# A change to a kernel

A Trainium2 kernel in Tile. Each change is traced through the code before it is run; then its result is given, and at the end why.

## The inputs

From the reference program:

~~~python
D_MODEL = 1024
BATCH = 1
SEQ = 256
DEPTH = 2
N_A = DEPTH // 2
N_B = DEPTH - N_A
H_A = 4
DK_A = D_MODEL // H_A
DV_A = 2 * DK_A
WIDTH_A = H_A * DV_A
CHUNK = 128
ROPE_BASE_A = 10000.0
H_B = 16
QK_NOPE = 128
QK_ROPE = 64
V_HEAD = 128
Q_LORA = 768
KV_LORA = 512
WIDTH_B = H_B * V_HEAD
Q_BLOCK = 128
ROPE_BASE_B = 10000.0
IN_A = H_A * DK_A * 2 + WIDTH_A + WIDTH_A
IN_B = Q_LORA + WIDTH_B
DEEPNORM_ALPHA = (2.0 * DEPTH) ** 0.25
DEEPNORM_BETA = (8.0 * DEPTH) ** -0.25
DEPTH_2 = 1
CHUNK_2 = 64
D_RNN = 1024
RNN_BLOCKS = 16
RNN_BLOCK_DIM = D_RNN // RNN_BLOCKS
CONV_WIDTH = 4
LRU_C = 8.0
N_HEADS = 16
N_KV_HEADS = 4
HEAD_DIM = 64
D_ATTN = N_HEADS * HEAD_DIM
D_KV = N_KV_HEADS * HEAD_DIM
IDX_HEADS = 8
IDX_DIM = 64
TOPK_MAX = 256
D_FF = 4 * D_MODEL
N_BRANCHES = 2
EPS = 1e-6
SPLITS = (D_RNN, D_RNN, D_ATTN, D_KV, D_KV, IDX_HEADS * IDX_DIM, IDX_DIM, IDX_HEADS, N_BRANCHES * D_MODEL)
_drawn_inputs = setup_inputs
def setup_inputs(seed=0):
    out = dict(first_inputs(seed))
    for name, value in second_inputs(seed + 1).items():
        if name != "x":
            out[name + "_2"] = value
    return out
def setup_inputs(seed=0):
    import zlib
    import numpy as np
    out = dict(_drawn_inputs(seed))
    spreads = {}
    factors = {'b_q_norm': 8.0,
     'kv_norm': 8.0,
     'norm1_w_2': 3.254,
     'rg_ba_2': 8.0,
     'rg_bx_2': 8.0,
     'q_norm_w_2': 8.0,
     'k_norm_w_2': 8.0,
     'idx_k_norm_w_2': 4.378,
     'gate_b_2': 8.0,
     'norm2_w_2': 3.208}
    for name, (base, spread) in spreads.items():
        noise = np.random.default_rng([zlib.crc32(name.encode()), seed]).standard_normal(out[name].shape)
        drawn = base * np.exp(spread * noise) if base else spread * noise
        out[name] = __import__('jax').numpy.asarray(drawn.astype(out[name].dtype))
    for name, factor in factors.items():
        out[name] = (out[name] * factor).astype(out[name].dtype)
    return out
~~~

## The kernel

This version passes the check below. Parts that the changes do not touch are left out, as marked.

~~~python
import numpy as np
import concourse.bass as bass
import concourse.tile as tile
from concourse import mybir
F32 = mybir.dt.float32
F32R = mybir.dt.float32r
BF16 = mybir.dt.bfloat16
AF = mybir.ActivationFunctionType
ALU = mybir.AluOpType
AX = mybir.AxisListType
P = 128
S = 256
D = 1024
ALPHA = 4.0 ** 0.25
NEG = -1.0e30
GONE = -3.0e38
RAW_BUFS = 4
W_BUFS = 8
AHEAD = 7
T2_BUFS = 13
LAG_A = 7
LAG_B = 6
LAG_C = 6
DEFER_S = 2
DEFER_O = 4
DEC_AT = 3
ON_DVE = {}
WARM = 8
OPENING = ((0, 1), (1, 1), (2, 2), (4, 2), (6, 2))
STEPS = ("w0 w1 b x0 x1 x2 x3 g0 z0 g1 x4 a z1 g2 x5 a z2 g3 x6 a z3 g4 x7 a z4 g5 a z5 g6 a z6 g7 a "
         "G00 z7 r a G01 a G10 G11 O00 O01 O10 O11").split()
A_ORDER = [("av", "ag", "aq", "ak")] + [("aq", "ak", "av", "ag")] * 3
def ar(a, b):
    return np.arange(a, b)
def head_pairs():
    return [(8 * (p // 4) + p % 4, 8 * (p // 4) + 4 + p % 4) for p in range(8)]
def plan():
    L = []
    def add(name, arr, k0, nk, cols):
        L.append((name, arr, k0, nk, np.asarray(cols)))
    for h in range(4):
        for nm in A_ORDER[h]:
# ... lines 43 to 46 left out
            else:
                o = h * 512 + (4096 if nm == "ag" else 2048)
                first = nm == "av" and h == 0
                for k0, nk in OPENING if first else ((0, 2), (2, 2), (4, 2), (6, 2)):
                    if first:
                        add("x", "xT", k0, nk, ar(0, 256))
                    add(nm, "a_in", k0, nk, ar(o, o + 512))
    for k in range(16):
        add("ao", "a_out", k, 1, ar(0, 1024))
# ... lines 56 to 61 left out
    for g in range(4):
        for pr in range(2):
            h0 = 4 * g + 2 * pr
            add("bqr", "uq", 0, 6, np.concatenate(
                [ar(hh * 192 + 128, hh * 192 + 192) for hh in (h0, h0 + 1)]))
        for pr in range(2):
            h0 = 4 * g + 2 * pr
            for hh in (h0, h0 + 1):
                add("bqn", "uq", 0, 6, ar(hh * 192, hh * 192 + 128))
# ... lines 71 to 90 left out
    for c in range(2):
        cols = np.concatenate([ar(oq + h * 64, oq + h * 64 + 64) for pr in prs[4 * c:4 * c + 4] for h in pr])
        for j in range(4):
            add("cq", "c_in", 2 * j, 2, cols)
# ... lines 95 to 109 left out
    def ff_in(g):
        if g == 0:
            for j in range(4):
                add("fi", "ff_in", 2 * j, 2, ar(0, 512))
        else:
            for m in ff_group(g):
                add("fi", "ff_in", 0, 8, ar(m * 128, m * 128 + 128))
# ... lines 117 to 123 left out
NFG = 15
def ff_group(g):
    return range(4) if g == 0 else range(2 * g + 2, 2 * g + 4)
ROWS = [("lng0", 1024), ("lnb0", 1024), ("qn", 768), ("kvn", 512), ("lng1", 1024), ("lnb1", 1024),
        ("norm1", 1024), ("idxn", 64), ("qkn", 128), ("gb00", 512), ("gb10", 512), ("gb01", 512),
        ("gb11", 512), ("norm2", 1024)]
NTA = 512 + 1024
NTB = 512 + 384
NTC = 384
ROW_IDX = sum(r[1] for r in ROWS[:7])
HALF = (slice(0, 64), slice(64, 128))
CT = ((0, slice(0, 128)), (1, slice(128, 384)))
class Piece:
    def __init__(self, h, l, nk, n):
        self.h = h[:, :nk * n].rearrange("p (k n) -> p k n", k=nk)
        self.l = l[:, :nk * n].rearrange("p (k n) -> p k n", k=nk)
        self.nk = nk
        self.n = n
def body(ctx, nc, tc, wpk, tabs, cols, rows, wab, xtok, out, start="A", stop="C"):
    PS = bass.MemoryType.PSUM
    big = ctx.enter_context(tc.tile_pool(name="big", bufs=1))
    t2p = ctx.enter_context(tc.tile_pool(name="t2p", bufs=T2_BUFS))
    rowp = ctx.enter_context(tc.tile_pool(name="rowp", bufs=6))
    smp = ctx.enter_context(tc.tile_pool(name="smp", bufs=12))
    rawp = ctx.enter_context(tc.tile_pool(name="rawp", bufs=RAW_BUFS))
    wp = ctx.enter_context(tc.tile_pool(name="wp", bufs=W_BUFS))
    accp = ctx.enter_context(tc.tile_pool(name="accp", bufs=4, space=PS))
    trp = ctx.enter_context(tc.tile_pool(name="trp", bufs=2, space=PS))
    attp = ctx.enter_context(tc.tile_pool(name="attp", bufs=2, space=PS))
    dma = nc.sync.dma_start
    V = nc.vector
    A = nc.scalar
    G = nc.gpsimd
    mm = nc.tensor.matmul
    def acc():
        return accp.tile([P, 512], F32, tag="acc", name="acc")
    def tr():
        return trp.tile([P, 512], F32, tag="tr", name="tr")
    def att():
        return attp.tile([P, 512], F32, tag="att", name="att")
    def t2():
        return t2p.tile([P, 512], F32, tag="t2", name="t2")
    def t2r():
        return t2p.tile([P, 512], F32R, tag="t2", name="t2r")
    def sm():
        return smp.tile([P, 16], F32, tag="sm", name="sm")
    def urgent(fn, *args):
        with tc.high_priority():
            fn(*args)
    def transpose(dst, src):
        nc.tensor.transpose(dst, src, ident)
    pieces = plan()
    first = 0
    if start != "A":
        mark = {"B": "bql", "C": "ci0"}[start]
        first = next(i for i, p in enumerate(pieces) if p[0] == mark)
    offs = np.concatenate([[0], np.cumsum([p[3] * len(p[4]) for p in pieces])]) * P
    ready = []
    state = {"fetch": first, "take": first}
    spare = {}
    for name in ("ao", "bo"):
        i0 = next(i for i, p in enumerate(pieces) if p[0] == name)
        spare[i0 + 9] = "s4"
        spare[i0 + 10] = "s5"
    def split(h, l, src, copy=None):
        (copy or A.copy)(h, src)
        V.tensor_sub(l, src, h.bitcast(F32))
    def fetch():
        i = state["fetch"]
        state["fetch"] += 1
        name, _, k0, nk, cs = pieces[i]
        w = nk * len(cs)
        if i < 2 * len(OPENING) and w <= 512:
            raw = t2()
        else:
            raw = rawp.tile([P, 1024], F32, tag="raw", name="raw")
        dma(raw[:, :w], wpk[int(offs[i]):int(offs[i + 1])].rearrange("(p c) -> p c", p=P))
        if name == "x":
            d = slice(k0 * 256, k0 * 256 + w)
            split(xTh[:, d], xTl[:, d], raw[:, :w])
            ready.append((name, None))
            return
        if i in spare:
            hl = big.tile([P, 2048], F32R, tag=spare[i], name="whl")
        else:
            hl = wp.tile([P, 2048], F32R, tag="whl", name="whl")
        split(hl[:, :w], hl[:, 1024:1024 + w], raw[:, :w], V.tensor_copy if i % 6 in ON_DVE.get(name, ()) else None)
        ready.append((name, Piece(hl[:, :1024], hl[:, 1024:], nk, len(cs))))
        state["last"] = hl[:, 1024:1025].bitcast(F32)
    later = []
    def defer(n, fn):
        later.append([n, fn])
    def settle():
        while later:
            later.pop(0)[1]()
    def take(name):
        for item in later:
            item[0] -= 1
        while later and later[0][0] <= 0:
            later.pop(0)[1]()
        while state["fetch"] < min(state["take"] + 1 + AHEAD, len(pieces)):
            fetch()
        state["take"] += 1
        got, pc = ready.pop(0)
        assert got == name, (got, name)
        return pc
    def mm3(ps, ah, al, bh, bl, st, sp):
        mm(ps, lhsT=ah, rhs=bh, start=st, stop=False)
        mm(ps, lhsT=ah, rhs=bl, start=False, stop=False)
        mm(ps, lhsT=al, rhs=bh, start=False, stop=sp)
    def ftile(ps, pc, off, act):
        ah, al = act
        for k in range(pc.nk):
            w = slice(off, off + 128)
            mm3(ps, pc.h[:, k, w], pc.l[:, k, w], ah[:, k], al[:, k], k == 0, k == pc.nk - 1)
    def tpart(ps, pc, act, t, k0, first, last):
        ah, al = act
        tk = slice(t * 128, t * 128 + 128)
        for k in range(pc.nk):
            mm3(ps, ah[:, k0 + k, tk], al[:, k0 + k, tk], pc.h[:, k], pc.l[:, k],
                first and k == 0, last and k == pc.nk - 1)
    def tgemm(name, npieces, act, before=None):
        ps = [None, None]
        k0 = 0
        for i in range(npieces):
            if before:
                before(i)
            pc = take(name)
            for t in range(2):
                if i == 0:
                    ps[t] = acc()
                tpart(ps[t][:, :pc.n], pc, act, t, k0, i == 0, i == npieces - 1)
            k0 += pc.nk
        return ps
    def tfirst(groups, act, done):
        held = [[take(name) for _ in range(n)] for name, n in groups]
        for t in range(2):
            for gi, pcs in enumerate(held):
                ps = acc()
                for i, pc in enumerate(pcs):
                    tpart(ps[:, :pc.n], pc, act, t, i * pc.nk, i == 0, i == len(pcs) - 1)
                done(gi, t, ps)
    def proj(name, nk, act, lag, done):
        ah, al = act
        pcs = {}
        ps = {}
        for i in range(nk + lag):
            if i < nk:
                pcs[i] = take(name)
            for t, k in ((0, i), (1, i - lag)):
                if not 0 <= k < nk:
                    continue
                if k == 0:
                    ps[t] = [acc(), acc()]
                tk = slice(t * 128, t * 128 + 128)
                pc = pcs[k]
                for n in range(2):
                    c = slice(n * 512, n * 512 + 512)
                    mm3(ps[t][n], ah[:, k, tk], al[:, k, tk], pc.h[:, 0, c], pc.l[:, 0, c],
                        k == 0, k == nk - 1)
                if k == nk - 1:
                    urgent(done, t, ps[t])
    def transposed(src, k0, n, dst, t, scale=None):
        for g in range(0, n, 4):
            c = min(4, n - g)
            ps = tr()
            for i in range(c):
                transpose(ps[:, i * 128:i * 128 + 128], src[:, (g + i) * 128:(g + i + 1) * 128])
            sl = (slice(None), slice(k0 + g, k0 + g + c), slice(t * 128, t * 128 + 128))
            v = ps[:, :c * 128].rearrange("p (k n) -> p k n", k=c)
            h, l = dst[0][sl], dst[1][sl]
            if scale is None:
                split(h, l, v)
            else:
                A.activation(out=h, in_=v, func=AF.Copy, scale=scale)
                V.scalar_tensor_tensor(l, v, scale, h.bitcast(F32), op0=ALU.mult, op1=ALU.subtract)
    def stacked(src, dst, n):
        v = dst.rearrange("p (j k n) -> p j k n", j=2, k=n)
        for j in range(2):
            own, other = HALF[j], HALF[1 - j]
            A.copy(v[own, j], src[own])
            V.tensor_sub(v[other, j], src[own], v[own, j].bitcast(F32))
    def parts(st, j, i):
        n = st.shape[1] // 2
        return st[:, j * n + i * 128:j * n + i * 128 + 128]
    def half_product(ps, st, j, bh, bl, first=True):
        mm(ps, lhsT=st, rhs=bh, start=first, stop=False)
        mm(ps, lhsT=st[HALF[j]], rhs=bl[HALF[j]], start=False, stop=True)
    def rsqrt(dst, src, n, mul, add):
        tmp = sm()
        V.tensor_scalar(tmp[:, :n], src, mul, add, op0=ALU.mult, op1=ALU.add)
        G.tensor_tensor(dst, tmp[:, :n], mhalf[:, :n], op=ALU.pow)
    def load(dst, src):
        if "last" in state:
            V.tensor_copy(dst[:, 0:1], state["last"])
        dma(dst, src)
    def row(name):
        i = [r[0] for r in ROWS].index(name)
        o = sum(r[1] for r in ROWS[:i])
        w = ROWS[i][1]
        got = []
        for c in range(0, w, 512):
            n = min(512, w - c)
            r = rowp.tile([P, 512], F32, tag="row", name="row")
            load(r[:, :n], rows[:, o + c:o + c + n])
            got.append(r[:, :n])
        return got
    def hilo(tag, kt, parts=2):
        t = big.tile([P, parts * kt * 256], F32R, tag=tag, name=tag)
        v = t.rearrange("p (a k n) -> p a k n", a=parts, k=kt)
        return [v[:, i] for i in range(parts)]
    def flat(tag, n):
        return big.tile([P, n], F32, tag=tag, name=tag)
    def wide(ap, m):
        return ap.unsqueeze(1).to_broadcast([P, m, ap.shape[1]])
    ident = flat("ident", 128)
    tiny = flat("tiny", 160)
    mhalf = tiny[:, 0:16]
    V.memset(mhalf, -0.5)
    wz = big.tile([P, 512], BF16, tag="rowk", name="wz")
    V.memset(wz, 0.0)
    warm = acc()
    for _ in range(WARM):
        mm(warm, lhsT=wz[:, 0:128], rhs=wz, start=True, stop=True)
    if start == "A":
        xt = big.tile([P, 4096], F32R, tag="s0", name="s0")
        xTh, xTl = xt[:, :2048], xt[:, 2048:]
        xT = [v.rearrange("p (k n) -> p k n", k=8) for v in (xTh, xTl)]
        tab = flat("tab", NTA)
        cosA = tab[:, 0:256]
        sinA = tab[:, 256:512]
        decA = tab[:, 512:1536].rearrange("p (h n) -> p h n", h=4)
        oT = hilo("s1", 16, 1) + hilo("s2", 16, 1)
        def ropeA(name):
            ps = acc().rearrange("p (m n) -> p m n", m=2)
            for m in range(2):
                ftile(ps[:, m], take(name), 0, xT)
            a = t2().rearrange("p (m n) -> p m n", m=2)
            b = t2().rearrange("p (m n) -> p m n", m=2)
            r = t2().rearrange("p (m n) -> p m n", m=2)
# ... lines 364 to 370 left out
        def decayed(h, q, k):
            st = att()
            for kk in range(2):
                mm(st[:, 0:256], lhsT=k[:, kk, 0:128], rhs=q[:, kk, :], start=kk == 0, stop=kk == 1)
            for kk in range(2):
                mm(st[:, 256:384], lhsT=k[:, kk, 128:256], rhs=q[:, kk, 128:256],
                   start=kk == 0, stop=kk == 1)
            pt = t2()
            V.tensor_mul(pt[:, 0:256], st[:, 0:256], decA[:, h])
            V.tensor_mul(pt[:, 256:384], st[:, 256:384], decA[:, h, 0:128])
            hd[h]["pt"] = [t2r(), t2r()]
            split(*(p[:, :384] for p in hd[h]["pt"]), pt[:, :384])
        def retained(h):
            (ph, pl), v, us = (hd[h][n] for n in ("pt", "v", "us"))
            for t in range(2):
                o = att()
                for i in range(t + 1):
                    c = slice((t + i) * 128, (t + i) * 128 + 128)
                    mm3(o, ph[:, c], pl[:, c], *v[i], i == 0, i == t)
                s = sm()
# ... lines 391 to 396 left out
        def tables(i):
            if i == 0:
                load(tab[:, :512], tabs[:, 128:640])
            if i == DEC_AT:
                load(tab[:, 512:], tabs[:, 640:128 + NTA])
                load(ident, tabs[:, 0:128])
        hd = {}
        for h in range(4):
            d = hd[h] = {}
            for part in A_ORDER[h]:
# ... lines 407 to 411 left out
                elif part == "av":
                    vps = tgemm("av", 4 if h else len(OPENING), xT, None if h else (lambda i: take("x")))
                    d["v"] = [[t2r(), t2r()] for _ in range(2)]
                    for t in range(2):
                        split(*d["v"][t], vps[t])
                else:
                    gps = tgemm("ag", 4, xT, tables if h == 0 else None)
# ... lines 419 to 424 left out
            defer(DEFER_O, lambda h=h: retained(h))
    xs = flat("xs", 2048).rearrange("p (t n) -> p t n", t=2)
    def normal(xin, t, ps):
        z = [t2(), t2()]
        s = sm()
        for n in range(2):
            V.scalar_tensor_tensor(z[n], xin[n], ALPHA, ps[n], op0=ALU.mult, op1=ALU.add, accum_out=s[:, n:n + 1])
        nm, rs = s[:, 4:5], s[:, 6:7]
        V.tensor_scalar(nm, s[:, 0:1], s[:, 1:2], -1.0 / 1024.0, op0=ALU.add, op1=ALU.mult)
        junk = t2()
        for n in range(2):
            A.activation(out=junk, in_=z[n], func=AF.Square, bias=nm, accum_out=s[:, 2 + n:3 + n])
        return z, nm, rs, s
    def inverse(rs, s):
        V.tensor_scalar(s[:, 5:6], s[:, 2:3], s[:, 3:4], 1024.0 * 1e-5, op0=ALU.add, op1=ALU.add)
        G.tensor_tensor(rs, s[:, 5:6], mhalf[:, 0:1], op=ALU.pow)
    def times(rowt, c):
        for r in rowt:
            G.tensor_scalar(r, r, c, None, op0=ALU.mult)
    def halves(x, t):
        return [x[:, t, 0:512], x[:, t, 512:1024]]
    def finish():
        for t in range(2):
            dma(out[t * 128:t * 128 + 128, :], xs[:, t])
# ... lines 449 to 453 left out
        def norm0(t, ps):
            z, nm, rs, s = normal(halves(xs, t), t, ps)
            zg = [t2(), t2()]
            for n in range(2):
                V.scalar_tensor_tensor(zg[n], z[n], nm, g[n], op0=ALU.add, op1=ALU.mult)
            inverse(rs, s)
            for n, x in enumerate(halves(xs, t)):
                V.scalar_tensor_tensor(x, zg[n], rs, b[n], op0=ALU.mult, op1=ALU.add)
                transposed(x, 4 * n, 4, x1T, t)
# ... lines 463 to 465 left out
    else:
        dma(ident, tabs[:, 0:128])
        dma(xs, xtok)
        if start == "B":
            x1T = hilo("s0", 8)
            for t in range(2):
                transposed(xs[:, t], 0, 8, x1T, t)
    pcol = flat("pcol", 80)
    load(pcol, cols)
    cw = pcol[:, 0:32].rearrange("p (m j) -> p m j", m=8)
# ... lines 476 to 482 left out
    A.activation(out=e, in_=lam, func=AF.Abs)
    A.activation(out=e, in_=e, func=AF.Exp, scale=-1.0)
    V.tensor_scalar(q, e, 2.0, None, op0=ALU.add)
# ... lines 486 to 494 left out
    V.scalar_tensor_tensor(spl, ser, 2.0, spl, op0=ALU.mult, op1=ALU.add)
    V.tensor_scalar(spl2, spl, -8.0, None, op0=ALU.mult)
    V.tensor_scalar(spln, spl, 4.0, None, op0=ALU.mult)
    V.tensor_scalar(spl, spl, -4.0, None, op0=ALU.mult)
    if start in "AB":
        tab = flat("tab", NTA)
        load(tab[:, :NTB], tabs[:, 128 + NTA:128 + NTA + NTB])
        cosB = tab[:, 0:256]
        sinB = tab[:, 256:512]
        maskB = tab[:, 512:896]
        qT = hilo("s4", 6)
        latT = hilo("s5", 4)
        def rmsn(ps, w, dst, t):
            s = sm()
            y = t2()
            A.activation(out=y, in_=ps, func=AF.Square, accum_out=s[:, 0:1])
            rsqrt(s[:, 2:3], s[:, 0:1], 1, 1.0 / 512.0, 1e-6)
            V.scalar_tensor_tensor(y, ps, s[:, 2:3], w, op0=ALU.mult, op1=ALU.mult)
            transposed(y, 0, 4, dst, t)
# ... lines 514 to 530 left out
                V.tensor_add(s[:, 0:1], s[:, 0:1], s[:, 1:2])
                rsqrt(sq[:, t:t + 1], s[:, 0:1], 1, 192.0 / 768.0, 192e-6)
        tfirst([("bql", 4), ("bql", 4)], x1T, ql_done)
        w2 = row("kvn")
        ps = tgemm("blat", 4, x1T)
        with tc.high_priority():
            for t in range(2):
                rmsn(ps[t], w2[0], latT, t)
        def ropeB(ps, m, dst):
            n = m * 256
            rot = t2()
            for i in range(4):
                a, b = 32 * i, 32 * (i ^ 1)
                A.copy(rot[a:a + 32, :n], ps[b:b + 32, :n])
            q = t2()
            V.tensor_mul(q[:, :n].rearrange("p (m n) -> p m n", m=m), ps[:, :n].rearrange("p (m n) -> p m n", m=m),
                         wide(cosB, m))
            r3 = rot[:, :n].rearrange("p (m n) -> p m n", m=m)
            V.tensor_mul(r3, r3, wide(sinB, m))
            V.tensor_add(dst, q[:, :n], rot[:, :n])
        kr = flat("rowk", 256)
        ps = acc()
        ftile(ps[:, :256], take("bkr"), 0, x1T)
        ropeB(ps, 1, kr)
        krs = big.tile([P, 512], F32R, tag="khl", name="krs")
        krh, krl = krs[:, 0:256], krs[:, 256:512]
        split(krh, krl, kr)
        oT = hilo("s1", 16, 1) + hilo("s2", 16, 1)
        def head(j, qn, qhl, qr, qs, pr, kn, khl, pl):
            c = slice(j * 128, j * 128 + 128)
            ck = slice(j * 256, j * 256 + 256)
            pj = HALF[j]
            sc = att()
            mm(sc[:, 0:128], lhsT=qn[:, c], rhs=kn[:, c], start=True, stop=False)
            mm(sc[:, 0:128], lhsT=qr[pj, pr * 256:pr * 256 + 128], rhs=kr[pj, 0:128], start=False, stop=True)
            mm3(sc[:, 128:384], qhl[:, 0, j], qhl[:, 1, j], khl[0][:, ck], khl[1][:, ck], True, False)
            half_product(sc[:, 128:384], parts(qs, j, pr), j, krh, krl, first=False)
            s = sm()
            pb = t2()
            for t, c in CT:
                V.tensor_tensor_reduce(out=pb[:, c], in0=sc[:, c], in1=maskB[:, c], scale=1.0,
                                       scalar=GONE, op0=ALU.add, op1=ALU.max, accum_out=s[:, t:t + 1])
            V.scalar_tensor_tensor(s[:, 2:4], s[:, 0:2], -1.0, sq, op0=ALU.mult, op1=ALU.mult)
            for t, c in CT:
                A.activation(out=pb[:, c], in_=pb[:, c], func=AF.Exp, scale=sq[:, t:t + 1],
                             bias=s[:, 2 + t:3 + t], accum_out=s[:, 4 + t:5 + t])
            V.reciprocal(s[:, 6:8], s[:, 4:6])
            for t, c in CT:
                V.tensor_scalar(pb[:, c], pb[:, c], s[:, 6 + t:7 + t], None, op0=ALU.mult)
            pp = tr()
            for i in range(3):
                transpose(pp[:, i * 128:i * 128 + 128], pb[:, i * 128:i * 128 + 128])
            pt = t2r()
            split(pt[:, 0:256], pt[:, 256:512], pp[:, 0:256])
            A.copy(pl, pp[:, 256:384])
            return pt, pl
        def mix(h, j, pt, vs, v, u):
            o = att()
            pt, pl = pt
            c = slice(j * 128, j * 128 + 128)
            mm3(o[:, 0:256], vs[:, c], vs[:, 256 + j * 128:384 + j * 128], pt[:, 0:256], pt[:, 256:512], True, False)
            mm(o[:, 128:256], lhsT=v[:, c], rhs=pl, start=False, stop=True)
            og = u[:, j * 256:j * 256 + 256]
            V.scalar_tensor_tensor(og, o[:, 0:256], 0.5, og, op0=ALU.mult, op1=ALU.mult)
            split(oT[0][:, h], oT[1][:, h], og)
        for g in range(4):
            ps = acc()
            for pr in range(2):
                ftile(ps[:, pr * 256:pr * 256 + 256], take("bqr"), 0, qT)
            qr = t2()
            ropeB(ps, 2, qr)
            qs = t2r()
            stacked(qr.rearrange("p (m n) -> p m n", m=2)[:, :, 128:256], qs, 2)
            for pr in range(2):
                ps = acc()
                for j in range(2):
                    ftile(ps[:, j * 256:j * 256 + 256], take("bqn"), 0, qT)
                pair = wp.tile([P, 2048], F32, tag="whl", name="pair")
                kn, qn, v, u = (pair[:, i * 512:i * 512 + 512] for i in range(4))
                pv = ps.rearrange("p (j n) -> p j n", j=2)
                A.copy(qn[:, 0:256].rearrange("p (j n) -> p j n", j=2), pv[:, :, 0:128])
                qhl = t2r().rearrange("p (a j n) -> p a j n", a=2, j=2)
                split(qhl[:, 0], qhl[:, 1], pv[:, :, 128:256])
                ps = acc()
                pc = take("bkn")
                for j in range(2):
                    ftile(ps[:, j * 256:j * 256 + 256], pc, j * 128, latT)
                pv = ps.rearrange("p (j n) -> p j n", j=2)
                A.copy(kn[:, 0:256].rearrange("p (j n) -> p j n", j=2), pv[:, :, 0:128])
                khl = [t2r(), t2r()]
                split(*khl, ps)
                ps = acc()
                pc = take("bv")
                for t in range(2):
                    tpart(ps[:, t * 256:t * 256 + 256], pc, latT, t, 0, True, True)
                vs = t2r()
                split(vs[:, 0:256], vs[:, 256:512], ps[:, 0:256])
                A.copy(v[:, 0:256], ps[:, 256:512])
                pts = [head(j, qn, qhl, qr, qs, pr, kn, khl, v[:, 256 + j * 128:384 + j * 128]) for j in range(2)]
                ps = acc()
                for j in range(2):
# ... lines 632 to 634 left out
                for j in range(2):
                    mix(4 * g + 2 * pr + j, j, pts[j], vs, v, u)
    def meansq(x, t, dst, power):
        s = sm()
        junk = t2()
        for n, h in enumerate(halves(x, t)):
            A.activation(out=junk, in_=h, func=AF.Square, accum_out=s[:, n:n + 1])
        V.tensor_scalar(s[:, 2:3], s[:, 0:1], s[:, 1:2], 1024.0 * 1e-6, op0=ALU.add, op1=ALU.add)
        if power == 1:
            G.tensor_tensor(dst, s[:, 2:3], mhalf[:, 0:1], op=ALU.pow)
        else:
            V.reciprocal(dst, s[:, 2:3])
    def normed(t, w):
        r2 = tiny[:, 18 + t:19 + t]
        meansq(xs, t, r2, 1)
        for n, x in enumerate(halves(xs, t)):
            h = t2()
            V.scalar_tensor_tensor(h, x, r2, w[n], op0=ALU.mult, op1=ALU.mult)
            transposed(h, 4 * n, 4, hT, t)
# ... lines 654 to 661 left out
        def norm1(t, ps):
            z, nm, rs, s = normal(halves(xs, t), t, ps)
            zg = [t2(), t2()]
            for n in range(2):
                V.scalar_tensor_tensor(zg[n], z[n], nm, g[n], op0=ALU.add, op1=ALU.mult)
            inverse(rs, s)
            for n, x in enumerate(halves(xs, t)):
                V.scalar_tensor_tensor(x, zg[n], rs, b[n], op0=ALU.mult, op1=ALU.add)
            if stop != "B":
                normed(t, w1)
        proj("bo", 16, oT, LAG_B, norm1)
        if stop == "B":
            return finish()
    else:
        w1 = row("norm1")
        times(w1, 32.0)
        hT = hilo("s0", 8)
        for t in range(2):
            normed(t, w1)
    tab = flat("tab", NTA)
    load(tab[:, :NTC], tabs[:, 128 + NTA + NTB:128 + NTA + NTB + NTC])
    sel = tab[:, 384:768]
    score = tab[:, 768:1152]
    qks = big.tile([P, 3072], F32R, tag="s4", name="qks")
    qs = [qks[:, 1024 * c:1024 * c + 1024] for c in range(2)]
    kh = [qks[:, 2048 + 512 * j:2560 + 512 * j].rearrange("p (k n) -> p k n", k=2) for j in range(2)]
    kl = big.tile([P, 512], F32R, tag="khl", name="kl").rearrange("p (k n) -> p k n", k=2)
    qkv = flat("s5", 2048)
    q0 = qkv[:, 0:1024].rearrange("p (k n) -> p k n", k=8)
    vC = qkv[:, 1024:1536].rearrange("p (t n) -> p t n", t=2)
    iq0 = qkv[:, 1536:2048].rearrange("p (k n) -> p k n", k=4)
    k0 = tab[:, 1152:1408].rearrange("p (k n) -> p k n", k=2)
    ik0 = tab[:, 1408:1536]
    ix = big.tile([P, 1536], F32R, tag="s1", name="ix")
    iqs, ikh, ikl = ix[:, 0:1024], ix[:, 1024:1280], ix[:, 1280:1536]
    iwt = tiny[:, 24:40]
    srow = flat("srow", 192)
    load(srow, rows[:, ROW_IDX:ROW_IDX + 192])
    widx, wqk = srow[:, 0:64], srow[:, 64:192]
    idx0 = {}
    def in_done(gi, t, ps):
        if gi == 0:
            idx0[t] = t2()
            iq = idx0[t]
            A.copy(iq[:, 0:256], ps[:, 0:256])
            V.tensor_scalar(iwt[:, t * 8:t * 8 + 8], ps[:, 320:328], 64.0 ** -0.5 * 8.0 ** -0.5, None, op0=ALU.mult)
            s = sm()
            ik = t2()
            A.activation(out=ik[:, 0:64], in_=ps[:, 256:320], func=AF.Square, accum_out=s[:, 0:1])
            rsqrt(s[:, 1:2], s[:, 0:1], 1, 1.0 / 64.0, 1e-6)
            for i in range(2):
                V.scalar_tensor_tensor(ik[:, i * 64:i * 64 + 64], ps[:, 256:320], s[:, 1:2], widx,
                                       op0=ALU.mult, op1=ALU.mult)
            p2 = tr()
            transpose(p2[:, 0:128], ik[:, 0:128])
            split(ikh[:, t * 128:t * 128 + 128], ikl[:, t * 128:t * 128 + 128], p2[:, 0:128])
            if t == 0:
                A.copy(ik0, p2[:, 0:128])
        elif gi == 1:
            iq = idx0[t]
            A.copy(iq[:, 256:512], ps[:, 0:256])
            p2 = tr()
            for i in range(4):
                transpose(p2[:, i * 128:i * 128 + 128], iq[:, i * 128:i * 128 + 128])
            p2 = p2.rearrange("p (k n) -> p k n", k=4)
            if t == 0:
                A.copy(iq0, p2)
            else:
                stacked(p2, iqs, 4)
        else:
            if t == 0:
                V.tensor_mul(wqk[:, 0:64], wqk[:, 0:64], wqk[:, 64:128])
            s = sm()
            kk = t2()
            for i in range(4):
                A.activation(out=kk[:, i * 64:i * 64 + 64], in_=ps[:, i * 64:i * 64 + 64], func=AF.Square,
                             accum_out=s[:, i:i + 1])
            rsqrt(s[:, 4:8], s[:, 0:4], 4, 1.0 / 64.0, 1e-6)
            for i in range(4):
                V.scalar_tensor_tensor(kk[:, i * 64:i * 64 + 64], ps[:, i * 64:i * 64 + 64], s[:, 4 + i:5 + i],
                                       wqk[:, 0:64], op0=ALU.mult, op1=ALU.mult)
            A.copy(vC[:, t], ps[:, 256:512])
            p2 = tr()
            for i in range(2):
                transpose(p2[:, i * 128:i * 128 + 128], kk[:, i * 128:i * 128 + 128])
            p2 = p2[:, 0:256].rearrange("p (k n) -> p k n", k=2)
            tk = slice(t * 128, t * 128 + 128)
            for j in range(2):
                own, other = HALF[j], HALF[1 - j]
                A.copy(kh[j][own, :, tk], p2[own])
                A.copy(kh[j][other, :, tk], p2[own])
                V.tensor_sub(kl[own, :, tk], p2[own], kh[j][own, :, tk].bitcast(F32))
            if t == 0:
                A.copy(k0, p2)
    tfirst([("ci0", 4), ("ci1", 2), ("ckv", 4)], hT, lambda gi, t, ps: urgent(in_done, gi, t, ps) if gi < 2 else in_done(gi, t, ps))
    prio = tc.high_priority()
    prio.__enter__()
    for g in range(4):
        rels = []
        for j in range(2):
            sc = att()
            mm(sc[:, 0:128], lhsT=iq0[HALF[j], g], rhs=ik0[HALF[j]], start=True, stop=True)
            half_product(sc[:, 128:384], parts(iqs, j, g), j, ikh, ikl)
            rel = t2()
            A.activation(out=rel[:, :384], in_=sc[:, :384], func=AF.Relu)
            rels.append(rel)
        for j in range(2):
            i = 2 * g + j
            for t, c in CT:
                prev = tab[:, c] if i == 0 else score[:, c]
                w = iwt[:, t * 8 + i:t * 8 + i + 1]
                V.scalar_tensor_tensor(score[:, c], rels[j][:, c], w, prev, op0=ALU.mult, op1=ALU.add)
    prio.__exit__(None, None, None)
    for t, c in CT:
        s = sm()
        for r in range(8):
            V.max(out=s[:, 0:8], in_=score[:, c])
            V.match_replace(out=score[:, c], in_to_replace=s[:, 0:8], in_values=score[:, c], imm_value=GONE)
        V.tensor_scalar(sel[:, c], score[:, c], -2.0e38, NEG, op0=ALU.is_gt, op1=ALU.mult)
    rq = tiny[:, 40:72].rearrange("p (t h) -> p t h", t=2)
    for c in range(2):
        ps = tgemm("cq", 4, hT)
        for t in range(2):
            q = t2()
            A.copy(q, ps[t])
            q2 = tr()
            A.activation(out=q2, in_=ps[t], func=AF.Square)
            s = sm()
            V.tensor_reduce(s[:, 0:8], q2.rearrange("p (h d) -> p h d", h=8), axis=AX.X, op=ALU.add)
            rsqrt(rq[:, t, c * 8:c * 8 + 8], s[:, 0:8], 8, 1.0, 64e-6)
            p2 = tr()
            for i in range(4):
                transpose(p2[:, i * 128:i * 128 + 128], q[:, i * 128:i * 128 + 128])
            p2 = p2.rearrange("p (k n) -> p k n", k=4)
            if t == 0:
                A.copy(q0[:, 4 * c:4 * c + 4], p2)
            else:
                stacked(p2, qs[c], 4)
    yr = []
    ya = hilo("s2", 8)
    def scores(p):
        blk = p // 4
        s = sm()
        mx = s[:, 0:4].rearrange("p (t j) -> p t j", t=2)
        nb = s[:, 4:8].rearrange("p (t j) -> p t j", t=2)
        pbs = [t2(), t2()]
        scs = [att(), att()]
        for j in range(2):
            mm(scs[j][:, 0:128], lhsT=q0[HALF[j], p], rhs=k0[HALF[j], blk], start=True, stop=True)
            half_product(scs[j][:, 128:384], parts(qs[blk], j, p % 4), j, kh[j][:, blk], kl[:, blk])
        for j in range(2):
            for t, c in CT:
                V.tensor_tensor_reduce(out=pbs[j][:, c], in0=scs[j][:, c], in1=sel[:, c], scale=1.0, scalar=GONE,
                                       op0=ALU.add, op1=ALU.max, accum_out=mx[:, t, j:j + 1])
        V.scalar_tensor_tensor(nb, mx, -1.0, rq[:, :, 2 * p:2 * p + 2], op0=ALU.mult, op1=ALU.mult)
        for j in range(2):
            for t, c in CT:
                A.activation(out=pbs[j][:, c], in_=pbs[j][:, c], func=AF.Exp, scale=rq[:, t, 2 * p + j:2 * p + j + 1],
                             bias=nb[:, t, j:j + 1], accum_out=s[:, 8 + 2 * j + t:9 + 2 * j + t])
        V.reciprocal(s[:, 12:16], s[:, 8:12])
        for j in range(2):
            for t, c in CT:
                V.tensor_scalar(pbs[j][:, c], pbs[j][:, c], s[:, 12 + 2 * j + t:13 + 2 * j + t], None, op0=ALU.mult)
        return pbs
    def values(p, pbs):
        g = 2 * (p // 4)
        pts = []
        for j in range(2):
            pp = tr()
            for i in range(3):
                transpose(pp[:, i * 128:i * 128 + 128], pbs[j][:, i * 128:i * 128 + 128])
            pt = t2()
            A.copy(pt[:, :384], pp[:, :384])
            pts.append(pt)
        o = att()
        for j in range(2):
            mm(o[64 * j:64 * j + 64, 0:256], lhsT=vC[:, 0, 64 * (g + j):64 * (g + j) + 64], rhs=pts[j][:, 0:256],
               start=True, stop=False)
        for j in range(2):
            mm(o[64 * j:64 * j + 64, 128:256], lhsT=vC[:, 1, 64 * (g + j):64 * (g + j) + 64],
               rhs=pts[j][:, 256:384], start=False, stop=True)
        split(ya[0][:, p], ya[1][:, p], o[:, 0:256])
    rnn = {}
    wbs = {}
    def rnn_weights(q):
        wbs[q] = []
        for i in range(2):
            wb = rowp.tile([P, 512], F32, tag="row", name="wb")
            load(wb, wab[:, q * 1024 + i * 512:q * 1024 + i * 512 + 512])
            wbs[q].append(wb)
    def rnn_space():
        two = flat("s1", 4096)
        one = [wp.tile([P, 2048], F32, tag="whl", name="buf") for _ in range(2)]
        for b in one:
            V.memset(b[:, 0:1], 0.0)
        for name, v in (("av", two[:, :2048]), ("gx", two[:, 2048:]), ("mv", one[0]), ("gl", one[1])):
            rnn[name] = v
    def tile8(name, m):
        return rnn[name][:, m * 256:m * 256 + 256]
    def conv(m):
        px = acc()[:, 0:256]
        ftile(px, take("crx"), 0, hT)
        xc = t2()[:, 0:256]
        A.activation(out=xc, in_=px, func=AF.Identity, scale=cw[:, m, 3:4], bias=cb[:, m:m + 1])
        for j in (2, 1, 0):
            d = 3 - j
            V.scalar_tensor_tensor(xc[:, d:], px[:, :256 - d], cw[:, m, j:j + 1], xc[:, d:],
                                   op0=ALU.mult, op1=ALU.add)
        return xc
    def gates(m, xc):
        wb = wbs[m // 4]
        zz = acc()
        for i in range(2):
            o = (m % 2) * 256 + i * 128
            mm(zz[:, i * 256:i * 256 + 256], lhsT=wb[(m % 4) // 2][:, o:o + 128], rhs=xc, start=True, stop=True)
        tt = t2()
        A.activation(out=tt[:, 0:256], in_=zz[:, 0:256], func=AF.Tanh, scale=0.5, bias=hba[:, m:m + 1])
        A.activation(out=tt[:, 256:512], in_=zz[:, 256:512], func=AF.Tanh, scale=0.5, bias=hbx[:, m:m + 1])
# ... lines 880 to 882 left out
        A.activation(out=tile8("av", m), in_=la, func=AF.Exp, scale=c, bias=c)
        A.activation(out=tile8("mv", m), in_=la, func=AF.Exp, scale=c2, bias=c2)
        A.activation(out=la, in_=la, func=AF.Tanh, scale=nc_, bias=nc_)
        V.scalar_tensor_tensor(tile8("mv", m), tile8("mv", m), 1.0, la, op0=ALU.add, op1=ALU.mult)
    def gelu(m):
        pg = acc()[:, 0:256]
        ftile(pg, take("crg"), 0, hT)
        w = t2()[:, 0:256]
        A.activation(out=w, in_=pg, func=AF.Square, scale=0.044715 ** 0.5)
        V.scalar_tensor_tensor(w, w, 1.0, pg, op0=ALU.add, op1=ALU.mult)
        A.activation(out=w, in_=w, func=AF.Tanh, scale=0.7978845608028654)
        V.scalar_tensor_tensor(tile8("gl", m), w, 1.0, pg, op0=ALU.add, op1=ALU.mult)
    def recur():
        yr.extend(hilo("s1", 8))
        A.activation(out=rnn["mv"], in_=rnn["mv"], func=AF.Sqrt)
        for q in range(2):
            c = slice(q * 1024, q * 1024 + 1024)
            mv, gx, gl = (rnn[name][:, c] for name in ("mv", "gx", "gl"))
            V.scalar_tensor_tensor(mv, mv, 0.5, gx, op0=ALU.mult, op1=ALU.mult)
# ... lines 902 to 905 left out
        for q in range(2):
            split(yr[0][:, 4 * q:4 * q + 4], yr[1][:, 4 * q:4 * q + 4],
                  rnn["mv"][:, q * 1024:q * 1024 + 1024].rearrange("p (m n) -> p m n", m=4))
    pend = {}
    def attend():
        p = pend["p"]
        with tc.high_priority():
            nxt = scores(p + 1) if p < 7 else None
            if p >= 0:
                values(p, pend["pbs"])
        pend.update(p=p + 1, pbs=nxt)
# ... lines 917 to 920 left out
    def gate_gemm(br, n):
        gb = row(f"gb{br}{n}")[0]
        gps = tgemm(f"cg{br}", 4, hT)
        for t in range(2):
            w = gts[br, n, t] = t2()
            V.tensor_add(w, gps[t], gb)
            A.activation(out=w, in_=w, func=AF.Tanh, scale=0.5)
    def gated(br, n, t, ps):
        w = gts[br, n, t]
        V.scalar_tensor_tensor(w, w, 1.0, ps, op0=ALU.add, op1=ALU.mult)
        if br == 0:
            return
        if not mT:
            for tag in ("s4", "s5"):
                mt = big.tile([P, 2048], F32R, tag=tag, name="mt")
                mT.append(mt.rearrange("p (k n) -> p k n", k=8))
        V.tensor_add(w, w, gts[0, n, t])
        transposed(w, 4 * n, 4, mT, t, scale=0.5)
    def out_gemm(br, n):
        name, y = (("cor", yr), ("coa", ya))[br]
        if (br, n) == (1, 1):
            tfirst([(name, 4)], y, lambda gi, t, ps: urgent(gated, br, n, t, ps))
        else:
            ops = tgemm(name, 4, y)
            for t in range(2):
                gated(br, n, t, ops[t])
# ... lines 947 to 967 left out
    times(w2, 32.0)
    h2T = hilo("s1", 8)
    def after_merge(t, ps):
        for n, x in enumerate(halves(xs, t)):
            V.tensor_add(x, ps[n], x)
            h = t2()
            V.tensor_mul(h, x, w2[n])
            transposed(h, 4 * n, 4, h2T, t)
    proj("cwo", 8, mT, LAG_C, after_merge)
    hid = {}
    def hidden(g):
        n = len(ff_group(g))
        hh = big.tile([P, n * 512], F32R, tag="s2" if g == 0 else ("s4", "s5")[g % 2], name="hh")
        hid[g] = hh.rearrange("p (a m n) -> p a m n", a=2, m=n)
        return hid[g]
    def relu2(ps):
        r = t2()
        A.activation(out=r, in_=ps, func=AF.Relu)
        V.tensor_mul(r, r, r)
        return r
    def ff_first(gi, t, ps):
        transposed(relu2(ps), 0, 4, [hid[0][:, 0], hid[0][:, 1]], t)
    def ff_in(g):
        if g == 0:
            hidden(0)
            tfirst([("fi", 4)], h2T, ff_first)
            return
        ps = att()
        for m in range(2):
            ftile(ps[:, m * 256:m * 256 + 256], take("fi"), 0, h2T)
        hh = hidden(g)
        split(hh[:, 0], hh[:, 1], relu2(ps).rearrange("p (m n) -> p m n", m=2))
    def ff_out(g):
        hh = hid.pop(g)
        ms = range(len(ff_group(g)))
        pcs = [take("fo") for _ in ms]
        for t in range(2):
            tk = slice(t * 128, t * 128 + 128)
            for n in range(2):
                c = slice(n * 512, n * 512 + 512)
                for m in ms:
                    mm3(fps[t][n], hh[:, 0, m, tk], hh[:, 1, m, tk], pcs[m].h[:, 0, c], pcs[m].l[:, 0, c],
                        g == 0 and m == 0, g == NFG - 1 and m == ms[-1])
    ff_in(0)
# ... lines 1012 to 1018 left out
    for t in range(2):
        for n in range(2):
            c = slice(n * 512, n * 512 + 512)
            o = t2()
            V.scalar_tensor_tensor(o, fps[t][n], r3[:, t:t + 1], xs[:, t, c], op0=ALU.mult, op1=ALU.add)
# ... lines 1024 to 1027 left out
    def angles(half):
        inv = (f(10000.0) ** (-np.arange(half, dtype=f) / f(half))).astype(f)
        ang = (np.arange(S, dtype=f)[:, None] * inv[None, :]).astype(f)
        return np.cos(ang).T.astype(f), np.sin(ang).T.astype(f)
# ... lines 1032 to 1050 left out
def pack(inp):
# ... lines 1052 to 1054 left out
    prs = head_pairs()
    order = np.concatenate([ar(h * 64, h * 64 + 64) for pr in prs for h in pr])
    arrs = {
        "xT": x.T, "a_in": g["a_w_in"][0], "a_out": g["a_w_out"][0], "b_in": g["b_w_in"][0],
# ... lines 1059 to 1061 left out
    }
    parts = []
    for name, a, k0, nk, cs in plan():
        w = arrs[a][k0 * 128:(k0 + nk) * 128][:, cs]
        parts.append(np.ascontiguousarray(w.reshape(nk, 128, len(cs)).transpose(1, 0, 2)).reshape(-1))
    wpk = np.concatenate(parts)
    rowv = {"lng0": g["ln_g"][0], "lnb0": g["ln_b"][0], "lng1": g["ln_g"][1], "lnb1": g["ln_b"][1],
            "qn": g["b_q_norm"][0], "kvn": g["kv_norm"], "norm1": g["norm1_w_2"][0], "norm2": g["norm2_w_2"][0],
# ... lines 1070 to 1075 left out
    def col(v):
        return v.reshape(8, 128).T
# ... lines 1078 to 1089 left out
def build(nc, aps, out, start="A", stop="C"):
    from contextlib import ExitStack
    with tile.TileContext(nc, schedule_with_timeline_sim=True) as tc:
        with ExitStack() as ctx:
            body(ctx, nc, tc, aps["wpk"], aps["tabs"], aps["cols"], aps["rows"], aps["wab"], aps["xtok"], out,
                 start, stop)
def kernel(**inputs):
    import concourse.bacc as bacc
    from concourse.bass_utils import run_bass_kernel_spmd
    arrays = pack(inputs)
    nc = bacc.Bacc("TRN2", target_bir_lowering=False, num_devices=1)
    aps = {n: nc.dram_tensor(n, a.shape, F32, kind="ExternalInput").ap() for n, a in arrays.items()}
    out = nc.dram_tensor("out", (S, D), F32, kind="ExternalOutput").ap()
    build(nc, aps, out)
    r = run_bass_kernel_spmd(nc, [arrays], core_ids=[0])
    return np.asarray(r.results[0]["out"]).reshape(1, S, D)
~~~

## The check

Each version is built for the chip and then run in the instruction-level simulator with its race detector on. The run must end, and the outputs must be finite and agree with the reference within bounds. A version can fail by a data race, a semaphore race, a deadlock, NaN or inf, wrong values, a read of memory that it has not written, or a refusal by the build. The simulator fills memory that was never written with NaN and refuses most reads of bytes that still belong to an earlier tile. Tile gives a tile its slot at its first write; tiles of one tag take their slots in the order in which the code first writes them, while other ready work may be reordered; a deadlock over slots is found when the kernel is built.

## Change 1, to the kernel above

~~~diff
--- before.py
+++ after.py
@@ -306,9 +306,9 @@
     def parts(st, j, i):
         n = st.shape[1] // 2
         return st[:, j * n + i * 128:j * n + i * 128 + 128]
-    def half_product(ps, st, j, bh, bl, first=True):
+    def half_product(ps, st, bh, bl, first=True):
         mm(ps, lhsT=st, rhs=bh, start=first, stop=False)
-        mm(ps, lhsT=st[HALF[j]], rhs=bl[HALF[j]], start=False, stop=True)
+        mm(ps, lhsT=st, rhs=bl, start=False, stop=True)
     def rsqrt(dst, src, n, mul, add):
         tmp = sm()
         V.tensor_scalar(tmp[:, :n], src, mul, add, op0=ALU.mult, op1=ALU.add)
@@ -548,23 +548,29 @@
             r3 = rot[:, :n].rearrange("p (m n) -> p m n", m=m)
             V.tensor_mul(r3, r3, wide(sinB, m))
             V.tensor_add(dst, q[:, :n], rot[:, :n])
-        kr = flat("rowk", 256)
+        kr = flat("rowk", 512)
+        kr, krz = kr[:, 0:256], kr[:, 256:512].rearrange("p (j n) -> p j n", j=2)
+        V.memset(krz, 0.0)
+        krs = big.tile([P, 1024], F32R, tag="khl", name="krs")
+        krh = krs[:, 0:256]
+        krl = krs[:, 256:768].rearrange("p (j n) -> p j n", j=2)
+        V.memset(krl.bitcast(F32), 0.0)
         ps = acc()
         ftile(ps[:, :256], take("bkr"), 0, x1T)
         ropeB(ps, 1, kr)
-        krs = big.tile([P, 512], F32R, tag="khl", name="krs")
-        krh, krl = krs[:, 0:256], krs[:, 256:512]
-        split(krh, krl, kr)
+        A.copy(krh, kr)
+        for j in range(2):
+            V.tensor_sub(krl[HALF[j], j], kr[HALF[j]], krh[HALF[j]].bitcast(F32))
+            V.tensor_copy(krz[HALF[j], j], kr[HALF[j], 0:128])
         oT = hilo("s1", 16, 1) + hilo("s2", 16, 1)
         def head(j, qn, qhl, qr, qs, pr, kn, khl, pl):
             c = slice(j * 128, j * 128 + 128)
             ck = slice(j * 256, j * 256 + 256)
-            pj = HALF[j]
             sc = att()
             mm(sc[:, 0:128], lhsT=qn[:, c], rhs=kn[:, c], start=True, stop=False)
-            mm(sc[:, 0:128], lhsT=qr[pj, pr * 256:pr * 256 + 128], rhs=kr[pj, 0:128], start=False, stop=True)
+            mm(sc[:, 0:128], lhsT=qr[:, pr * 256:pr * 256 + 128], rhs=krz[:, j], start=False, stop=True)
             mm3(sc[:, 128:384], qhl[:, 0, j], qhl[:, 1, j], khl[0][:, ck], khl[1][:, ck], True, False)
-            half_product(sc[:, 128:384], parts(qs, j, pr), j, krh, krl, first=False)
+            half_product(sc[:, 128:384], parts(qs, j, pr), krh, krl[:, j], first=False)
             s = sm()
             pb = t2()
             for t, c in CT:
@@ -685,15 +691,22 @@
     qks = big.tile([P, 3072], F32R, tag="s4", name="qks")
     qs = [qks[:, 1024 * c:1024 * c + 1024] for c in range(2)]
     kh = [qks[:, 2048 + 512 * j:2560 + 512 * j].rearrange("p (k n) -> p k n", k=2) for j in range(2)]
-    kl = big.tile([P, 512], F32R, tag="khl", name="kl").rearrange("p (k n) -> p k n", k=2)
+    kl = big.tile([P, 1024], F32R, tag="khl", name="kl").rearrange("p (j k n) -> p j k n", j=2, k=2)
+    V.memset(kl.bitcast(F32), 0.0)
     qkv = flat("s5", 2048)
     q0 = qkv[:, 0:1024].rearrange("p (k n) -> p k n", k=8)
-    vC = qkv[:, 1024:1536].rearrange("p (t n) -> p t n", t=2)
-    iq0 = qkv[:, 1536:2048].rearrange("p (k n) -> p k n", k=4)
-    k0 = tab[:, 1152:1408].rearrange("p (k n) -> p k n", k=2)
-    ik0 = tab[:, 1408:1536]
-    ix = big.tile([P, 1536], F32R, tag="s1", name="ix")
-    iqs, ikh, ikl = ix[:, 0:1024], ix[:, 1024:1280], ix[:, 1280:1536]
+    vC = qkv[:, 1024:2048].rearrange("p (t g j n) -> p t g j n", t=2, g=2, j=2)
+    kz = flat("rowk", 512).rearrange("p (j k n) -> p j k n", j=2, k=2)
+    V.memset(qkv[:, 1024:2048], 0.0)
+    V.memset(kz, 0.0)
+    ix = big.tile([P, 2048], F32R, tag="s1", name="ix")
+    iqs, ikh = ix[:, 0:1024], ix[:, 1024:1280]
+    ikl = ix[:, 1280:1792].rearrange("p (j n) -> p j n", j=2)
+    V.memset(ikl.bitcast(F32), 0.0)
+    ix0 = flat("s2", 768)
+    iq0 = ix0[:, 0:512].rearrange("p (k n) -> p k n", k=4)
+    ik0 = ix0[:, 512:768].rearrange("p (j n) -> p j n", j=2)
+    V.memset(ik0, 0.0)
     iwt = tiny[:, 24:40]
     srow = flat("srow", 192)
     load(srow, rows[:, ROW_IDX:ROW_IDX + 192])
@@ -714,9 +727,13 @@
                                        op0=ALU.mult, op1=ALU.mult)
             p2 = tr()
             transpose(p2[:, 0:128], ik[:, 0:128])
-            split(ikh[:, t * 128:t * 128 + 128], ikl[:, t * 128:t * 128 + 128], p2[:, 0:128])
-            if t == 0:
-                A.copy(ik0, p2[:, 0:128])
+            tk = slice(t * 128, t * 128 + 128)
+            A.copy(ikh[:, tk], p2[:, 0:128])
+            for j in range(2):
+                own = HALF[j]
+                V.tensor_sub(ikl[own, j, tk], p2[own, 0:128], ikh[own, tk].bitcast(F32))
+                if t == 0:
+                    A.copy(ik0[own, j], p2[own, 0:128])
         elif gi == 1:
             iq = idx0[t]
             A.copy(iq[:, 256:512], ps[:, 0:256])
@@ -740,7 +757,9 @@
             for i in range(4):
                 V.scalar_tensor_tensor(kk[:, i * 64:i * 64 + 64], ps[:, i * 64:i * 64 + 64], s[:, 4 + i:5 + i],
                                        wqk[:, 0:64], op0=ALU.mult, op1=ALU.mult)
-            A.copy(vC[:, t], ps[:, 256:512])
+            for j in range(2):
+                A.copy(vC[:, t, :, j, j * 64:j * 64 + 64],
+                       ps[:, 256:512].rearrange("p (g j n) -> p g j n", g=2, j=2)[:, :, j])
             p2 = tr()
             for i in range(2):
                 transpose(p2[:, i * 128:i * 128 + 128], kk[:, i * 128:i * 128 + 128])
@@ -750,9 +769,9 @@
                 own, other = HALF[j], HALF[1 - j]
                 A.copy(kh[j][own, :, tk], p2[own])
                 A.copy(kh[j][other, :, tk], p2[own])
-                V.tensor_sub(kl[own, :, tk], p2[own], kh[j][own, :, tk].bitcast(F32))
-            if t == 0:
-                A.copy(k0, p2)
+                V.tensor_sub(kl[own, j, :, tk], p2[own], kh[j][own, :, tk].bitcast(F32))
+                if t == 0:
+                    A.copy(kz[own, j], p2[own])
     tfirst([("ci0", 4), ("ci1", 2), ("ckv", 4)], hT, lambda gi, t, ps: urgent(in_done, gi, t, ps) if gi < 2 else in_done(gi, t, ps))
     prio = tc.high_priority()
     prio.__enter__()
@@ -760,8 +779,8 @@
         rels = []
         for j in range(2):
             sc = att()
-            mm(sc[:, 0:128], lhsT=iq0[HALF[j], g], rhs=ik0[HALF[j]], start=True, stop=True)
-            half_product(sc[:, 128:384], parts(iqs, j, g), j, ikh, ikl)
+            mm(sc[:, 0:128], lhsT=iq0[:, g], rhs=ik0[:, j], start=True, stop=True)
+            half_product(sc[:, 128:384], parts(iqs, j, g), ikh, ikl[:, j])
             rel = t2()
             A.activation(out=rel[:, :384], in_=sc[:, :384], func=AF.Relu)
             rels.append(rel)
@@ -807,8 +826,8 @@
         pbs = [t2(), t2()]
         scs = [att(), att()]
         for j in range(2):
-            mm(scs[j][:, 0:128], lhsT=q0[HALF[j], p], rhs=k0[HALF[j], blk], start=True, stop=True)
-            half_product(scs[j][:, 128:384], parts(qs[blk], j, p % 4), j, kh[j][:, blk], kl[:, blk])
+            mm(scs[j][:, 0:128], lhsT=q0[:, p], rhs=kz[:, j, blk], start=True, stop=True)
+            half_product(scs[j][:, 128:384], parts(qs[blk], j, p % 4), kh[j][:, blk], kl[:, j, blk])
         for j in range(2):
             for t, c in CT:
                 V.tensor_tensor_reduce(out=pbs[j][:, c], in0=scs[j][:, c], in1=sel[:, c], scale=1.0, scalar=GONE,
@@ -824,7 +843,7 @@
                 V.tensor_scalar(pbs[j][:, c], pbs[j][:, c], s[:, 12 + 2 * j + t:13 + 2 * j + t], None, op0=ALU.mult)
         return pbs
     def values(p, pbs):
-        g = 2 * (p // 4)
+        g = p // 4
         pts = []
         for j in range(2):
             pp = tr()
@@ -835,11 +854,9 @@
             pts.append(pt)
         o = att()
         for j in range(2):
-            mm(o[64 * j:64 * j + 64, 0:256], lhsT=vC[:, 0, 64 * (g + j):64 * (g + j) + 64], rhs=pts[j][:, 0:256],
-               start=True, stop=False)
+            mm(o[:, 0:256], lhsT=vC[:, 0, g, j], rhs=pts[j][:, 0:256], start=j == 0, stop=False)
         for j in range(2):
-            mm(o[64 * j:64 * j + 64, 128:256], lhsT=vC[:, 1, 64 * (g + j):64 * (g + j) + 64],
-               rhs=pts[j][:, 256:384], start=False, stop=True)
+            mm(o[:, 128:256], lhsT=vC[:, 1, g, j], rhs=pts[j][:, 256:384], start=False, stop=j == 1)
         split(ya[0][:, p], ya[1][:, p], o[:, 0:256])
     rnn = {}
     wbs = {}
~~~

### Trace

1. Hunks in order.
 - `half_product` loses `j`; its second matmul contracts all 128 partitions.
 - Block B: `kr` under tag "rowk" grows from 256 to 512 columns and gains `krz`. `krs` under tag "khl" grows from 512 to 1024 columns. Both get memsets.
 - `head`: full-partition operands `qr`, `krz[:, j]`, `krl[:, j]`.
 - Block C buffers: `kl` ("khl", 1024 columns), `vC` 1024 columns of "s5", `kz` ("rowk", 512), `ix` ("s1", 2048), `ix0` ("s2", 768).
 - `in_done`: per-half writes to `ikl`, `ik0`, `vC`, `kl`, `kz`.
 - Index loop, `scores`, `values`: matmuls over full partitions; `values` accumulates both heads into `o[:, 0:256]`.

2. `half_product` values. `stacked` puts the high part on `v[own, j]` and the low part on `v[other, j]`. The first matmul gives qh·kh + ql·kh, since `kh[j]` holds the same rows on both halves. The second formerly used `HALF[j]` alone; now it needs `bl` zero on the other half. For `kl`, `V.memset(kl.bitcast(F32), 0.0)` precedes `V.tensor_sub(kl[own, j, :, tk], ...)`, which writes own rows only, so the product stays qh·kl. `ikl` and `krl` have the same pair of lines. The sums agree with the old ones.

3. Does `krz` cover what `head` reads? It is [128, 2, 128], zeroed and then filled with `V.tensor_copy(krz[HALF[j], j], kr[HALF[j], 0:128])`. For j=0, rows 64–127 are 0 against the other head's finite `qr` rows. `kr[:, 0:256]` is written by `ropeB` before the copies. The operands `qr` and `krz` are both F32, as `qr` and `kr` were. Correct.

4. Shapes in block C.
 - `kl`: 2·2·256 = 1024; `kl[:, j, blk]` is [128, 256], matching `sc[:, 128:384]`.
 - `kz`: 2·2·128 = 512; `kz[own, j]` is [64, 2, 128], and `p2[own]` is [64, 2, 128] at t=0.
 - `ik0`: 256/2 = 128 columns per j.
 - `vC`: 2·2·2·128 = 1024. The copy target `vC[:, t, :, j, j*64:j*64+64]` is [128, 2, 64], and the source `(g j n)` slice at j is [128, 2, 64].
 - Source head is 2g+j; the old code read head 2·(p//4)+j, and `g = p // 4` now gives the same head: p=0 reads heads 0 and 1, p=7 reads heads 2 and 3.
 No index runs past its tensor.

5. PSUM in `values`. The j=0 matmul starts over `o[:, 0:256]`, all four quadrants; j=1 does not start and adds. Its zero columns leave head 0's rows unchanged, and head 0's zero columns leave rows 64–127 at 0 before j=1 adds. The two later matmuls add onto columns 128–255, whose written-bits are already set. The Trainium skill (PSUM) states that a matmul without `first_mm` adds where the bit is set and overwrites where it is clear. The old form had two starts in disjoint quadrants; the new single start clears the same bank once. The sum is right.

6. Slot turnover.
 - "rowk": `wz`, then `kr`, then `kz`; `kr`'s last reader is `head` at g=3, ahead of `V.memset(kz, 0.0)` in code.
 - "s2": `oT[1]`, last read by `proj("bo", ...)`, then `ix0`, then `ya`. `iq0` and `ik0` are last read in the index loop, before `values` first writes `ya`.
 - "s1": `ix` is followed by `two`, first written from `rnn_space` onward.
 - "s5": `latT`, the spare `whl`, then `qkv`.
 Could one of these wait on itself? Each earlier tile's last use stands before the next tile's first write in the printed order, so no cycle shows.

7. Is the zeroing through `bitcast(F32)` of F32R tiles legal? The engine write is a plain 4-byte memset in SBUF, aligned. Whether the builder objects to an F32R matmul operand partly written as F32 is not settled by any line, and the Trainium skill does not say. It is left out of the verdict.

8. Space. Growth is 1024 B in "rowk" (1024 to 2048) and 2048 B in "khl" (2048 to 4096). Does that still fit? Printed tags of `big`, bytes per partition:
 - s0 4096·4 = 16384; s1 16·256·4 = 16384; s2 16384: 49152.
 - s4 3072·4 = 12288: 61440. s5 8192: 69632.
 - tab 1536·4 = 6144: 75776. xs 8192: 83968.
 - srow 768, ident 512, tiny 640, pcol 320: 86208.
 - rowk 2048: 88256. khl 4096: 92352.
 Other pools: t2 13·2048 = 26624; row 6·2048 = 12288; sm 12·64 = 768; raw 4·4096 = 16384; whl 8·8192 = 65536; together 121600.
 The new total is at least 213952 B.

9. The limit. The Trainium skill (SBUF) gives 224 KiB active per partition less 16 KiB of descriptor scratch, about 208 KiB, or 212992 B. The old printed sum is 213952 − 3072 = 210880, which fits with 2112 B over, consistent with the passing version. The new sum is 960 B above. Do the left-out lines relieve this? They can only add a tag or enlarge one; every term above is a lower bound from a printed allocation.

10. Can tags share room? `big` has `bufs=1` and each tag keeps its own slot sized to its largest tile. All pools enter through the same `ExitStack` and stay open until the end of `body`. "khl" is 4096 B because of both `krs` and `kl`; trimming either alone would not change it. The overflow does not depend on schedule.

11. Weighing. Algebra, indices, PSUM accumulation and slot order all close. The one finding is the SBUF total: 213952 B against 212992 B, met when pools are placed, before anything runs. The remaining doubt is that the limit is stated as approximate and the margin is under 1 KiB. The forecast is that the build refuses the kernel for lack of space.

Verdict before the run: the build refuses it (chance of passing: 27 in 100).

### Result

The version was refused by the build.

~~~text
ValueError: Not enough space for pool "wp" with 64 kb per partition, max_allocated=0 in MemoryType.SB. There was 62.90625 kb per partition left
  Pool allocated at kernel.py:149
  line 1120, in kernel: build(nc, aps, out)
  line 1110, in build: with ExitStack() as ctx:
~~~

## Trying a fix

Steps 8 to 10 found this fault. The message's pool "wp" needs 64 kb, W_BUFS = 8 buffers of 8192 B, and 62.90625 kb was left: 1120 B short, close to step 9's 960 B. Halving "rowk" recovers 1024 B; moving `srow` into "s2" recovers 768 B more.

~~~diff
--- before.py
+++ after.py
@@ -549,6 +549,6 @@
             V.tensor_mul(r3, r3, wide(sinB, m))
             V.tensor_add(dst, q[:, :n], rot[:, :n])
-        kr = flat("rowk", 512)
-        kr, krz = kr[:, 0:256], kr[:, 256:512].rearrange("p (j n) -> p j n", j=2)
+        kr = flat("rowk", 256)
+        krz = tab[:, 896:1152].rearrange("p (j n) -> p j n", j=2)
         V.memset(krz, 0.0)
         krs = big.tile([P, 1024], F32R, tag="khl", name="krs")
@@ -697,17 +697,18 @@
     q0 = qkv[:, 0:1024].rearrange("p (k n) -> p k n", k=8)
     vC = qkv[:, 1024:2048].rearrange("p (t g j n) -> p t g j n", t=2, g=2, j=2)
-    kz = flat("rowk", 512).rearrange("p (j k n) -> p j k n", j=2, k=2)
+    kz = [v.rearrange("p (k n) -> p k n", k=2) for v in (flat("rowk", 256), tab[:, 1152:1408])]
     V.memset(qkv[:, 1024:2048], 0.0)
-    V.memset(kz, 0.0)
+    for v in kz:
+        V.memset(v, 0.0)
     ix = big.tile([P, 2048], F32R, tag="s1", name="ix")
     iqs, ikh = ix[:, 0:1024], ix[:, 1024:1280]
     ikl = ix[:, 1280:1792].rearrange("p (j n) -> p j n", j=2)
     V.memset(ikl.bitcast(F32), 0.0)
-    ix0 = flat("s2", 768)
+    ix0 = flat("s2", 960)
     iq0 = ix0[:, 0:512].rearrange("p (k n) -> p k n", k=4)
     ik0 = ix0[:, 512:768].rearrange("p (j n) -> p j n", j=2)
     V.memset(ik0, 0.0)
     iwt = tiny[:, 24:40]
-    srow = flat("srow", 192)
+    srow = ix0[:, 768:960]
     load(srow, rows[:, ROW_IDX:ROW_IDX + 192])
     widx, wqk = srow[:, 0:64], srow[:, 64:192]
@@ -772,5 +773,5 @@
                 V.tensor_sub(kl[own, j, :, tk], p2[own], kh[j][own, :, tk].bitcast(F32))
                 if t == 0:
-                    A.copy(kz[own, j], p2[own])
+                    A.copy(kz[j][own], p2[own])
     tfirst([("ci0", 4), ("ci1", 2), ("ckv", 4)], hT, lambda gi, t, ps: urgent(in_done, gi, t, ps) if gi < 2 else in_done(gi, t, ps))
     prio = tc.high_priority()
@@ -827,5 +828,5 @@
         scs = [att(), att()]
         for j in range(2):
-            mm(scs[j][:, 0:128], lhsT=q0[:, p], rhs=kz[:, j, blk], start=True, stop=True)
+            mm(scs[j][:, 0:128], lhsT=q0[:, p], rhs=kz[j][:, blk], start=True, stop=True)
             half_product(scs[j][:, 128:384], parts(qs[blk], j, p % 4), kh[j][:, blk], kl[:, j, blk])
         for j in range(2):
~~~

The two moves free 1792 B against the missing 1120 B, so "wp" should fit with 672 B over. Columns 896 to 1151 of `tab` lie past `NTB`, and 1152 to 1407 formerly held `k0`. `srow` is last read in `in_done`, before `ya` takes "s2". Left-out users of those columns are unlikely. The main risk is a fault that the refusal hid, such as the F32 zeroing of F32R operands, so passing is likely but not certain. Chance of passing: 83 in 100.

The patched version passed the check.

The pass confirms that the freed space suffices for "wp" and that no second fault stopped the check; the patched version was not run on a chip. The patch cures the fault for the check and keeps the full-partition products. It gives up the early load of `srow`, which now waits for the last reads of `oT[1]` in "s2". That left-out lines leave the `tab` columns alone was a guess, and the pass does not test the hunks singly.

## Why change 1 failed

A tag with `bufs=1` reserves its largest tile on every partition, and pools that are open together share one SBUF. The refusal falls at "wp" because `big`, `t2p`, `rowp`, `smp` and `rawp` come before it in the code. Before the change nothing but slack protected these lines: without the growth of 3072 B, the kernel fitted with 1952 B to spare.

On a chip. The build refuses this version, so no program exists and nothing reaches a chip.

The trace in hindsight. The forecast was right. Steps 8 to 10 decided it, and they hold. The printed sum was declared a lower bound; the 160 B by which the real shortage exceeds step 9's figure may lie in left-out lines, in rounding or in the limit, which is only approximate. The message settles that the approximate limit does not save the version. Step 7's doubt is settled, as far as the check goes, by the patched version, which keeps `V.memset(ikl.bitcast(F32), 0.0)` and its fellows unchanged. Step 6 left the first spare `whl` (from "ao") out of its "s5" list, which alters nothing.

To carry over. When a change widens tiles, add up each tag's largest tile in bytes per partition times its number of buffers, over all the pools open at once, and compare the sum with the room in SBUF.
